# A change to a kernel

A Trainium2 kernel in raw Bass. Each change is traced through the code before it is run; then its result is given, and at the end why.

## The inputs

From the reference program:

~~~python
D_MODEL = 1024
BATCH = 1
SEQ = 1024
DEPTH = 1
MIX_WIDTH = 512
N_BRANCH = 4
MLA_HEADS = 8
QK_NOPE = 64
QK_ROPE = 32
V_HEAD = 64
Q_LORA = 384
KV_LORA = 256
ROPE_THETA = 10000.0
Q_BLOCK = 128
POOL_WINDOWS = (2, 4, 8, 16)
POOL_GROUP = MIX_WIDTH // 4
SSD_HEADS = 8
SSD_HEADDIM = 64
SSD_GROUPS = 2
SSD_STATE = 64
SSD_CHUNK = 128
CONV_WIDTH = 4
SSD_XBC = SSD_HEADS * SSD_HEADDIM + 2 * SSD_GROUPS * SSD_STATE
LRU_BLOCKS = 8
LRU_BLOCK = MIX_WIDTH // LRU_BLOCKS
LRU_C = 8.0
D_FF = 4 * D_MODEL
PLE_DIM = 256
EPS = 1e-6
SPLIT_SIZES = (Q_LORA, KV_LORA, QK_ROPE,
               MIX_WIDTH,
               MIX_WIDTH, SSD_XBC, SSD_HEADS,
               MIX_WIDTH, MIX_WIDTH,
               N_BRANCH * D_MODEL)
IN_COLS = sum(SPLIT_SIZES)
GRID_W = 64
CTX_LEN = 256
CHUNK = 64
GLA_HEADS = 4
GLA_DK = 64
GLA_DV = 128
GLA_GATE_RANK = 16
GLA_GATE_TAU = 16.0
RET_HEADS = 4
RET_DK = 128
RET_DV = 128
RET_GAMMA_EXP0 = 5
ROPE_BASE = 10000.0
N_EXPERTS = 16
EXPERT_FF = 1408
def setup_inputs(seed=0):
    out = dict(first_inputs(seed))
    for name, value in second_inputs(seed + 1).items():
        if name != "x":
            out[name + "_2"] = value
    return out
def setup_inputs(seed=0):
    import zlib
    import numpy as np
    out = dict(_drawn_inputs(seed))
    spreads = {}
    factors = {'q_norm': 8.0,
     'kv_norm': 8.0,
     'ssd_conv_b': 7.222,
     'lru_conv_b': 3.253,
     'lru_b_a': 64.0,
     'lru_b_i': 64.0,
     'g_ple': 7.845,
     'norm1_w_2': 4.745,
     'gla_gate_b_2': 5.283,
     'gla_norm_w_2': 8.0,
     'ret_norm_w_2': 8.0,
     'norm2_w_2': 6.914}
    for name, (base, spread) in spreads.items():
        noise = np.random.default_rng([zlib.crc32(name.encode()), seed]).standard_normal(out[name].shape)
        drawn = base * np.exp(spread * noise) if base else spread * noise
        out[name] = jnp.asarray(drawn.astype(out[name].dtype))
    for name, factor in factors.items():
        out[name] = (out[name] * factor).astype(out[name].dtype)
    return out
~~~

## The kernel

This version passes the check below. Parts that the changes do not touch are left out, as marked.

~~~python
from contextlib import ExitStack
import numpy as np
import concourse.bass as bass
from concourse import mybir
F32 = mybir.dt.float32
F32R = mybir.dt.float32r
I32 = mybir.dt.int32
U32 = mybir.dt.uint32
ALU = mybir.AluOpType
AF = mybir.ActivationFunctionType
AX = mybir.AxisListType
EPS = 1e-6
T = 1024
S = 1280
# ... lines 15 to 29 left out
class Count:
    def __init__(self):
        self.at, self.holder, self.strict = {}, {}, False
# ... lines 33 to 36 left out
    def bank(self, b, *event):
        was = self.holder.get(b, ("none",))
        self.holder[b] = event
# ... lines 40 to 43 left out
    def up(self, *event):
        self.n += self.by
        if event:
            self.count.at[event] = (self.sem, self.n)
        return self.sem, self.by
# ... lines 49 to 55 left out
    def wait_ge(self, sem, value):
        return self
    def then_inc(self, sem, by):
        return self
# ... lines 60 to 90 left out
def program(nc, I, out):
    ctx = ExitStack()
    on = Count()
# ... lines 94 to 120 left out
    bank = [ctx.enter_context(nc.psum_tensor(f"bank{i}", [128, 512], F32))[:, :] for i in range(8)]
# ... lines 122 to 128 left out
    def half(h):
        return slice(h * 512, h * 512 + 512)
# ... lines 131 to 138 left out
    res = sb("res", 8 * T)
    aq2 = sb("aq2", 2 * T)
    acq, ac2 = aq2[:, 0:T], aq2[:, T:2 * T]
# ... lines 142 to 146 left out
    XH, XL = sb("XH", 8 * T, F32R, c1), sb("XL", 8 * T, F32R, c1)
    first = on.first = sem("first").sem
    def xc(j):
        return res[:, j * T:(j + 1) * T]
# ... lines 151 to 161 left out
    N_OUT, N_FF, N_PLE, N_OUT2 = 92, 100, 132, N_IN2 + 29
    NT = len(tiles)
    w_raw = [dma_sem(f"w_raw{i}") for i in range(3)]
    w_hi, w_lo, w_used = sem("w_hi"), sem("w_lo"), sem("w_used")
    def w_load(e, n):
        if n >= NT:
            return
        src, K = tiles[n]
        if n >= 3:
            e.wait_ge(*on("w_lo", n - 3))
        e.dma_start(WR[:, n % 3 * 1024:n % 3 * 1024 + K * 128], src).then_inc(*w_raw[n % 3].up("w_raw", n))
    def w_split_hi(e, n):
# ... lines 174 to 177 left out
        if n >= 2:
            e.wait_ge(*on("w_used", n - 2))
        e.wait_ge(*on("w_raw", n))
        e.activation(hi, raw, AF.Copy).then_inc(*w_hi.up("w_hi", n))
    def w_split_lo(e, n):
# ... lines 183 to 187 left out
        e.tensor_tensor(WL[:, n % 2 * 1024:n % 2 * 1024 + m], raw, hi.bitcast(F32), ALU.subtract).then_inc(
            *w_lo.up("w_lo", n))
    def gemm_steps(e, n, x, a, b, bk, last, at_k=None):
# ... lines 191 to 202 left out
        mm.then_inc(*w_used.up("gemm", n, a))
        if last:
            on.at["w_used", n] = on.at["gemm", n, a]
    def gemm(*args):
        for _ in gemm_steps(*args):
            pass
    def rstd_pe(e, acc, n, banks, key):
        for h in range(0, n, 512):
            b, m = banks[h // 512], min(512, n - h)
            e.wait_ge(*on.bank(b, *key, "mean", h // 512))
            e.matmul(bank[b][:, 0:m], ones, acc[:, h:h + m], start=True, stop=True).then_inc(
                *pe_norm.up(*key, "sum", h // 512))
    def rstd_act(e, r, D, n, banks, key):
        if act_norm.n:
            e.wait_ge(*act_norm.now)
        e.activation(warm, cn("eps"), AF.Ln).then_inc(*act_norm.up())
        for h in range(0, n, 512):
            b, m = banks[h // 512], min(512, n - h)
            e.wait_ge(*on(*key, "sum", h // 512))
            e.activation(r[:, h:h + m], bank[b][:, 0:m], AF.Ln, scale=1.0 / D, bias=cn("eps")).then_inc(
                *act_norm.up(*key, "mean", h // 512))
        for h in range(0, n, 512):
            m = min(512, n - h)
            e.wait_ge(*on(*key, "mean", h // 512))
            e.activation(r[:, h:h + m], r[:, h:h + m], AF.Exp, scale=-0.5).then_inc(
                *act_norm.up(*key, "rstd", h // 512))
# ... lines 229 to 248 left out
    def first_pe(e):
        e.wait_ge(*on("par"))
        e.wait_ge(*on("a0.sum", 7))
        rstd_pe(e, acq, T, (0, 1), ("a0",))
    def first_act(e):
        for j in range(8):
            e.wait_ge(*on("x", j // 2))
            if j > 2:
                e.wait_ge(*on("a0.sum", j - 2))
            dst = acq if j == 0 else sq[:, j % 2 * T:j % 2 * T + T]
            e.activation(dst, xc(j), AF.Square).then_inc(*a0_act.up("a0.sq", j))
# ... lines 260 to 263 left out
        for h in range(2):
            for j in range(8):
                e.wait_ge(*on("a0.x", h, j))
                o = j * T + h * 512
                e.activation(XH[:, o:o + 512], xc(j)[:, half(h)], AF.Copy).then_inc(*a0_act.up("a0.hi", h, j))
        e.wait_ge(*on("par"))
        e.activation(cf, pr("cc", 0, 16), AF.Tanh, scale=0.5).then_inc(*a0_act.up("a0.cf"))
    def first_dve(e):
        for j in range(1, 8):
# ... lines 273 to 275 left out
            e.tensor_tensor(acq, acq, sq[:, j % 2 * T:j % 2 * T + T], ALU.add).then_inc(*a0_dve.up("a0.sum", j))
        def low(h, j):
            if j % 2 == 0:
                o = j * T + h * 512
                e.wait_ge(*on("a0.hi", h, j))
                e.tensor_tensor(XL[:, o:o + 512], xc(j)[:, half(h)], XH[:, o:o + 512].bitcast(F32),
                                ALU.subtract).then_inc(*a0_dve.up("a0.lo", h, j))
# ... lines 283 to 294 left out
    def first_pool(e):
        w_split_lo(e, 0)
        w_split_lo(e, 1)
        for h in range(2):
            for j in range(1, 8, 2):
                o = j * T + h * 512
                e.wait_ge(*on("a0.hi", h, j))
                e.tensor_tensor(XL[:, o:o + 512], xc(j)[:, half(h)], XH[:, o:o + 512].bitcast(F32),
                                ALU.subtract).then_inc(*a0_pool.up("a0.lo", h, j))
# ... lines 304 to 318 left out
    def inproj_act(e):
        for m in range(60):
            for h in range(2):
                if h == 0 or m >= 28:
                    e.wait_ge(*on("gemm", m, h * 512))
# ... lines 324 to 330 left out
    def inproj_dve(e):
        for m in range(60):
            for h in range(2):
                if h == 1 and m < 28:
                    e.wait_ge(*on("gemm", m, 512))
# ... lines 336 to 415 left out
    def attention_pe(e, st):
# ... lines 417 to 423 left out
        for s, key in enumerate(("q", "kv")):
            e.wait_ge(*on("mla.sum", s))
# ... lines 426 to 596 left out
        V = mla_dve
# ... lines 598 to 667 left out
        V = mla_dve
# ... lines 669 to 685 left out
        V = mla_dve
# ... lines 687 to 891 left out
        V = ssd_dve
# ... lines 893 to 961 left out
    def ssd_dve_(e, st):
        V = ssd_dve
# ... lines 964 to 973 left out
        e.tensor_tensor(deN, bank[7][:, 0:64], acN, ALU.subtract).then_inc(*V.up("ssd.de"))
# ... lines 975 to 1031 left out
    def ssd_pre_dve(e, h):
        V = ssd_dve
        g, i = h // 4, h % 2
        Lh, Mh = (a[:, i * T:(i + 1) * T] for a in LM[h // 2 % 2])
        for k in range(2):
# ... lines 1037 to 1039 left out
            for cc in range(4 * k, 4 * k + 4):
                e.tensor_scalar(Lh[:, cc * 128:cc * 128 + 128], bank[B_S[0][k]][:, cc % 4 * 128:cc % 4 * 128 + 128],
                                acN[:, cc * 8 + h:cc * 8 + h + 1], 0.0, ALU.subtract, ALU.min).then_inc(
# ... lines 1043 to 1132 left out
        V = lru_dve
# ... lines 1134 to 1222 left out
    def pool_dve(e, st):
        V = pl_dve
        for g in range(4):
# ... lines 1226 to 1240 left out
            e.tensor_tensor(d[:, 16:32], d[:, 16:32], rw[:, 16:32], ALU.subtract).then_inc(*V.up())
            e.scalar_tensor_tensor(d[:, 32:], cur[:, 32:], 1.0 / (2 << g), rw[:, 32:], ALU.mult, ALU.subtract).then_inc(
# ... lines 1243 to 1247 left out
    YH, YL = sb("YH", 8 * T, F32R, c2), sb("YL", 8 * T, F32R, c2)
# ... lines 1249 to 1254 left out
    br_act, br_dve, br_pool = sem("act_branch"), sem("dve_branch"), sem("pool_branch")
    ff_pe, ff_act, ff_dve, ff_pool = sem("pe_ff"), sem("act_ff"), sem("dve_ff"), sem("pool_ff")
# ... lines 1257 to 1270 left out
    rN = stg[:, T:2 * T]
# ... lines 1272 to 1282 left out
    def branch_sp(e):
# ... lines 1284 to 1287 left out
        for n in range(32):
            b, m = divmod(n, 8)
            w_load(e, 60 + n + 3)
# ... lines 1291 to 1298 left out
        for m in range(8):
            for h in range(2):
                if m:
                    e.wait_ge(*on("wo.ev", m - 1, h))
                e.dma_start(ac2[:, half(h)], I["xT"][m][:, half(h)]).then_inc(*d_xin[h].up("wo.x", m, h))
            if m < 5:
                w_load(e, N_OUT + m + 3)
# ... lines 1306 to 1310 left out
            e.wait_ge(*on("br.ylo", n - 4))
        e.dma_start(tj(yr, n % 4), D_y[n]).then_inc(*d_yin[n % 4].up("br.y", n))
    def branch_pe(e):
        for n in range(32):
            b, m = divmod(n, 8)
            off = b % 2 * 4 * T
            for h in range(2):
                bk = (2 * n + h) % 8
                e.wait_ge(*on.bank(bk, "br.ev", n, h))
                gemm(e, 60 + n, xs(T, off=off), h * 512, h * 512 + 512, bk, h == 1,
# ... lines 1321 to 1327 stand in the diff
    def branch_y_act(e, b, j):
        n = 4 * b + j
        o = (b % 2 * 4 + j) * T
        e.wait_ge(*on("br.y", n))
        if b > 1:
            e.wait_ge(*on("w_used", 60 + 8 * (b - 2) + 7))
        e.activation(XH[:, o:o + T], tj(yr, n % 4), AF.Copy).then_inc(*br_act.up("br.yhi", n))
    def branch_act(e):
        join(e, "pool")
# ... lines 1337 to 1339 left out
        for n in range(32):
            b, m = divmod(n, 8)
# ... lines 1342 to 1345 left out
        for h in range(2):
            for j in range(8):
                o = j * T + h * 512
                e.wait_ge(*on("br.acc", 24 + j, h))
                e.wait_ge(*on("w_used", 91))
                e.activation(XH[:, o:o + 512], mrg[:, o:o + 512], AF.Copy).then_inc(*br_act.up("wo.hi", h, j))
        e.wait_ge(*on("wo.lo", 1, 7))
        for m in range(8):
            if m < 6:
                w_split_hi(e, N_OUT + m + 2)
# ... lines 1356 to 1370 stand in the diff
        e.activation(YH[:, o:o + 512], xc(m)[:, half(h)], AF.Copy, scale=pr(gain, m)).then_inc(*A.up(nxt + ".hi", h, m))
    def next_lo(e, V, nxt, gain, m, h):
        o = m * T + h * 512
        e.wait_ge(*on(nxt + ".hi", h, m))
        e.scalar_tensor_tensor(YL[:, o:o + 512], xc(m)[:, half(h)], pr(gain, m), YH[:, o:o + 512].bitcast(F32),
                               ALU.mult, ALU.subtract).then_inc(*V.up(nxt + ".lo", h, m))
    def sum_sq_act(e, A, key, m, h):
        q = 2 * m + h
        e.wait_ge(*on(key + ".res", m, h))
        if m:
            if q >= 6:
                e.wait_ge(*on(key + ".q_free", q - 4))
            e.activation(q_slot(q), xc(m)[:, half(h)], AF.Square).then_inc(*A.up(key + ".sq", m, h))
        else:
            e.activation(acq[:, half(h)], xc(m)[:, half(h)], AF.Square).then_inc(*A.up(key + ".sq", m, h))
    def branch_dve(e):
        V = br_dve
        join(e, "pool")
        join(e, "inproj")
        def y_lo(b, j):
# ... lines 1391 to 1393 left out
            e.tensor_tensor(XL[:, o:o + T], tj(yr, n % 4), XH[:, o:o + T].bitcast(F32), ALU.subtract).then_inc(
# ... lines 1395 to 1397 left out
        for n in range(32):
            b, m = divmod(n, 8)
# ... lines 1400 to 1403 left out
            for h in range(2):
                bk = (2 * n + h) % 8
                dst = mrg[:, m * T + h * 512:m * T + h * 512 + 512]
                e.wait_ge(*on("gemm", 60 + n, h * 512))
                e.wait_ge(*on("br.g", n))
                e.scalar_tensor_tensor(g_[:, half(h)] if b else dst, g_[:, half(h)], 1.0, bank[bk][:, :], ALU.add,
                                       ALU.mult).then_inc(*V.up("br.ev", n, h))
# ... lines 1411 to 1414 left out
        def low(h, j):
            if j % 2 == 0:
                o = j * T + h * 512
                e.wait_ge(*on("wo.hi", h, j))
                e.tensor_tensor(XL[:, o:o + 512], mrg[:, o:o + 512], XH[:, o:o + 512].bitcast(F32),
                                ALU.subtract).then_inc(*V.up("wo.lo", h, j))
        for h in range(2):
            for j in range(8):
                low(h, j)
        for m in range(8):
# ... lines 1425 to 1447 stand in the diff
        if 2 <= q < 16:
            e.wait_ge(*on(key + ".sq", q // 2, q % 2))
            a = acq[:, half(q % 2)]
            e.tensor_tensor(a, a, q_slot(q), ALU.add).then_inc(*V.up(key + ".q_free", q))
            on.at[key + ".sum",] = on.at[key + ".q_free", q]
    def branch_pool(e):
        for n in range(32):
            w_split_lo(e, 62 + n)
        for h in range(2):
            for j in range(1, 8, 2):
                o = j * T + h * 512
                e.wait_ge(*on("wo.hi", h, j))
                e.tensor_tensor(XL[:, o:o + 512], mrg[:, o:o + 512], XH[:, o:o + 512].bitcast(F32),
                                ALU.subtract).then_inc(*br_pool.up("wo.lo", h, j))
        for m in range(6):
# ... lines 1463 to 1477 stand in the diff
        return -(-base[name] // 32) * 32
    def quarter(a, k):
        return a[:, k * 512:k * 512 + 512]
    YLf, XHf, XLf = (placed(f"{n}f", addr(n), 8 * T) for n in ("YL", "XH", "XL"))
    FACTOR_AT = {B11: range(4), B21: range(4, 8), T1: range(8, 12), B22: range(12, 16), T2: range(0, 8, 2),
                 T3: range(8, 16, 2), T4: range(1, 9, 2)}
    def FH(i, k):
        return quarter(XH if i in (T2, T3, T4) else YH, FACTOR_AT[i][k])
# ... lines 1486 to 1492 stand in the diff
                          placed("aqr", addr("aq2"), 2048, F32R))
    UH_ = [quarter(WH, 0), quarter(WH, 1), quarter(WRr, 0), quarter(WH, 2), quarter(WH, 3), quarter(aqr, 2)]
    UL_ = [quarter(WL, 0), quarter(WL, 1), quarter(WRr, 1), quarter(WL, 2), quarter(WL, 3), quarter(aqr, 3)]
    last_h, last_l = (quarter(XH, 15), quarter(aqr, 0)), (quarter(XL, 15), quarter(aqr, 1))
    US = [a11, a12, quarter(WRf, 1), quarter(WLf, 2), quarter(WLf, 3), s3_at, a22]
    UP_SUM = {2: (a21, a22, ALU.add), 3: (US[2], a11, ALU.subtract), 4: (a12, US[3], ALU.subtract),
              5: (a11, a21, ALU.subtract)}
    def UH(n, i):
        return last_h[n % 2] if i == 6 else UH_[i]
# ... lines 1502 to 1504 left out
    def rN_(h):
        return rN[:, half(h)]
    UP_OUT = ((0, 0), (0, 1), (1, 1), (1, 0))
    def up_slot_free(e, n, b):
        if n:
            e.wait_ge(*on("h.out", 2 * n - 2 + UP_OUT[b][0], UP_OUT[b][1]))
        else:
            e.wait_ge(*on("w_used", N_FF - 1))
    def up_load(e, n):
        for t in range(2):
            if n == 0:
                e.wait_ge(*on("w_lo", (97, 99)[t]))
            else:
                for i in (4, 5):
                    e.wait_ge(*on("up.sum", n - 1, i))
# ... lines 1520 to 1522 left out
    def up_unit_free(e, n, i):
        if i == 6:
            e.wait_ge(*(on("up.mm", n - 2, 6) if n > 1 else on("ff", "sum", 1) if n else on("w_used", N_FF - 1)))
        elif n:
            e.wait_ge(*on("up.mm", n - 1, i))
        else:
            e.wait_ge(*(on("w_used", 98), on("w_used", 98), on("w_lo", 98), on("w_used", 99), on("w_used", 99),
                        on("wo.ev", 7, 1))[i])
    def up_sum(e, n, i):
        p, q, op = UP_SUM[i]
        for t in range(2):
            e.wait_ge(*on("up.raw", n, t))
        if i == 5:
            e.wait_ge(*(on("up.lo", n - 1, 5) if n else on("w_used", N_FF - 1)))
        else:
            up_unit_free(e, n, i)
        if i in (3, 4):
            e.wait_ge(*on("up.sum", n, i - 1))
        e.tensor_tensor(US[i], p, q, op).then_inc(*ff_dve.up("up.sum", n, i))
    def up_hi(e, n, i):
        if i in UP_SUM:
            e.wait_ge(*on("up.sum", n, i))
        else:
            e.wait_ge(*on("up.raw", n, i // 6))
        if i in (0, 1, 5, 6):
            up_unit_free(e, n, i)
        e.activation(UH(n, i), US[i], AF.Copy).then_inc(*ff_act.up("up.hi", n, i))
    def up_lo(e, n, i):
        e.wait_ge(*on("up.hi", n, i))
        if i in (2, 3):
            e.wait_ge(*on("up.sum", n, i + 1))
        e.tensor_tensor(UL(n, i), US[i], UH(n, i).bitcast(F32), ALU.subtract).then_inc(*ff_pool.up("up.lo", n, i))
    def block_of(m, h):
        return ((B11, None), (B21, B22))[m // 4][h], m % 4
    def gain(m, h):
        return xc(m)[:, half(h)], pr("g_mlp", m)
    def block_hi(e, m, h):
        i, k = block_of(m, h)
        if i is None:
            factor_hi(e, T1, k)
            return
        x, g = gain(m, h)
        e.wait_ge(*on("wo.res", m, h))
        e.activation(FH(i, k), x, AF.Copy, scale=g).then_inc(*br_act.up("ff.phi", i, k))
    def block_lo(e, m, h):
        i, k = block_of(m, h)
        if i is None:
            e.wait_ge(*on("wo.res", k, 1))
            e.tensor_tensor(FS(T1, k), xc(k)[:, half(1)], xc(k)[:, half(0)], ALU.subtract).then_inc(
                *br_dve.up("ff.psum", T1, k))
            e.wait_ge(*on("ff.phi", T1, k))
            e.scalar_tensor_tensor(FL(T1, k), FS(T1, k), pr("g_mlp", k), FH(T1, k).bitcast(F32), ALU.mult,
                                   ALU.subtract).then_inc(*br_dve.up("ff.plo", T1, k))
            return
        x, g = gain(m, h)
        e.wait_ge(*on("ff.phi", i, k))
        e.scalar_tensor_tensor(FL(i, k), x, g, FH(i, k).bitcast(F32), ALU.mult, ALU.subtract).then_inc(
# ... lines 1580 to 1609 stand in the diff
        q, k = divmod(j, 8)
        if q == 0:
            e.wait_ge(*on("up.mm", 15, (0, 1, 2, 4)[k // 2]))
        elif q == 1:
            e.wait_ge(*on("up.mm", 15, 6))
            for o in UP_OUT:
                e.wait_ge(*on("h.out", 30 + o[0], o[1]))
        else:
            e.wait_ge(*on("w_used", N_FF + 8 * q - 9))
        for h in range(2):
            e.wait_ge(*on("h.out", j, h))
        e.dma_start(DS[q % 2][:, k * T:(k + 1) * T], D_f[j]).then_inc(*d_fin[k].up("h.in", j))
    def down_hi(e, j):
        q, k = divmod(j, 8)
        e.wait_ge(*on("h.in", j))
        e.activation(DH[q % 2][:, k * T:(k + 1) * T], DS[q % 2][:, k * T:(k + 1) * T], AF.Copy).then_inc(
            *ff_act.up("ff.fhi", j))
    def down_lo(e, s, j):
        q, k = divmod(j, 8)
# ... lines 1629 to 1634 stand in the diff
        t, h = UP_OUT[b]
        e.wait_ge(*on("up.sq", n, b))
        e.dma_start(D_f[2 * n + t][:, half(h)], c_slots[b]).then_inc(*d_hout[b].up("h.out", 2 * n + t, h))
    def ff_sp(e):
        up_load(e, 1)
        for n in range(15):
            if n:
                up_store(e, n - 1, 3)
            up_store(e, n, 0)
            if n < 14:
                up_load(e, n + 2)
            up_store(e, n, 1)
            up_store(e, n, 2)
        for t in (0, 2):
            for i in (4, 5):
                e.wait_ge(*on("up.sum", 15, i))
            for i in (0, 1, 6):
# ... lines 1652 to 1685 stand in the diff
                e.wait_ge(*on.bank(bk, "up.free", n, i))
                e.wait_ge(*on("up.lo", n, i))
                for k in range(4):
                    if n == 0:
                        e.wait_ge(*on("ff.plo", i, k))
                    whi, wlo = (w(n, i)[:, k * 128:k * 128 + 128] for w in (UH, UL))
                    xhi, xlo = FH(i, k), FL(i, k)
                    e.matmul(bank[bk][:, :], whi, xhi, start=k == 0, stop=False)
# ... lines 1694 to 1701 stand in the diff
                for i in range(2):
                    for h in range(2):
                        e.wait_ge(*on("ada.diag", i))
                        e.wait_ge(*on.bank(4 + 2 * i + h, "ada.ev", 47, i))
                        for k in range(4):
                            o = (4 * h + k) * 128
                            mm = e.matmul(bank[4 + 2 * i + h][:, k * 128:k * 128 + 128], ones, (ac2, acq)[i][:, o:o + 128],
                                          start=True, stop=True)
                        mm.then_inc(*ff_pe.up("ada.bc", i, h))
            for h in range(2):
                bk = (2 * t + h) % 4
                e.wait_ge(*on.bank(bk, "ff.ev", t, h))
                gemm(e, N_FF + t, xs(T, DH[q % 2], DL[q % 2]), h * 512, h * 512 + 512, bk, h == 1,
                     (lambda k: e.wait_ge(*on("ff.flo", 8 * q + k))) if m == 0 else None)
    def up_keep(e, n):
        e.wait_ge(*(on("up.ev", n - 1, 3) if n else on("w_used", N_FF - 1)))
        e.wait_ge(*on("up.mm", n, 0))
        e.activation(first_kept, bank[up_bank(n, 0)][:, :], AF.Copy).then_inc(*ff_act.up("up.free", n, 0))
    def up_square(e, n, b):
        e.wait_ge(*on("up.ev", n, b))
# ... lines 1722 to 1737 stand in the diff
                up_hi(e, n + 1, i)
            up_square(e, n, 0)
            up_hi(e, n + 1, 2)
            up_hi(e, n + 1, 3)
            up_square(e, n, 1)
            up_hi(e, n + 1, 4)
            up_square(e, n, 2)
            up_hi(e, n + 1, 5)
            up_square(e, n, 3)
        up_keep(e, 15)
        down_hi(e, 0)
# ... lines 1749 to 1768 stand in the diff
                    if t == 24 and h == 0:
                        e.wait_ge(*on("w_used", N_FF + 23))
                    next_hi(e, A, "ff", "ple", "g_ple", m, h)
# ... lines 1772 to 1782 stand in the diff
            def relu(b):
                e.wait_ge(*V.now)
                e.scalar_tensor_tensor(c_slots[b], c_slots[b], 0.0, rN_(UP_OUT[b][1]), ALU.max, ALU.mult).then_inc(
                    *V.up("up.ev", n, b))
            e.wait_ge(*on("up.mm", n, 1))
            e.wait_ge(*on("up.free", n, 0))
            e.wait_ge(*on("ff", "rstd", 1))
            up_slot_free(e, n, 0)
            e.tensor_tensor(c11, p1, first_kept, ALU.add).then_inc(*V.up("up.free", n, 1))
            relu(0)
            if n < 15:
                up_sum(e, n + 1, 2)
            else:
                down_lo(e, V, 0)
                down_lo(e, V, 1)
# ... lines 1798 to 1803 left out
            if n < 15:
                up_sum(e, n + 1, 3)
# ... lines 1806 to 1809 left out
            if n < 15:
                up_sum(e, n + 1, 4)
                up_sum(e, n + 1, 5)
            else:
                down_lo(e, V, 4)
                down_lo(e, V, 5)
# ... lines 1816 to 1829 left out
        for i in range(2):
            for k in range(8):
                e.tensor_scalar((ac2, acq)[i][:, k * 128:k * 128 + 128], ident, cf[:, 2 * k + i:2 * k + i + 1], None,
                                ALU.mult).then_inc(*V.up("ada.diag", i))
        for t in range(32):
            q, m = divmod(t, 8)
            a = list(ada_of(t))
            for h in range(2):
                for i in a[2 * h:2 * h + 2]:
                    ada_dve(e, i)
                rs = xc(m)[:, half(h)]
                e.wait_ge(*on("gemm", N_FF + t, h * 512))
                e.tensor_tensor(rs, rs, bank[(2 * t + h) % 4][:, :], ALU.add).then_inc(*V.up("ff.ev", t, h))
                if q == 3:
                    on.at["ff.res", m, h] = V.now
                    sum_sq_dve(e, V, "ff", m, h)
                    next_lo(e, V, "ple", "g_ple", m, h)
        sum_sq_dve(e, V, "ff", 8, 0)
# ... lines 1848 to 1851 left out
    def ada_dve(e, a):
        V = ff_dve
        raw = (ac2, acq)[a % 2]
        e.wait_ge(*on("ada", a))
        for i in range(2):
            to = mod[:, a, i:i + 1]
            for h in range(2):
                if a == 0:
                    e.wait_ge(*on("ada.bc", i, h))
                e.wait_ge(*V.now)
                e.tensor_tensor_reduce(quarter(stg, h), raw[:, half(h)], bank[4 + 2 * i + h][:, :], 1.0,
# ... lines 1863 to 1878 stand in the diff
        w_split_lo(e, N_FF)
        down_lo(e, ff_pool, 2)
# ... lines 1881 to 1888 stand in the diff
        e.dma_start(pT, I["pT"]).then_inc(*d_p.up("pT"))
        for t in range(len(PLE)):
            w_load(e, N_PLE + t + 3)
    def ple_bank(t, i):
        return (sum(8 if two else 2 for two, _ in PLE[:t]) + i) % 8
    def ple_pe(e):
        for t, (two, m) in enumerate(PLE):
            if two:
                gemm_p(e, t, m)
                continue
            for h in range(2):
                bk = ple_bank(t, h)
                e.wait_ge(*on.bank(bk, "ple.ev", m, h))
                gemm(e, N_PLE + t, xs(T, YH, YL), h * 512, h * 512 + 512, bk, h == 1,
                     (lambda k: e.wait_ge(*on("ple.lo", h, k))) if m == 0 else None)
                if m + h == 0:
                    norm_pe(e, NORM_PLE)
    def gemm_p(e, t, q):
        n = N_PLE + t
        e.wait_ge(*on("w_lo", n))
        e.wait_ge(*on("ple.plo", 3))
        for i in range(8):
            m, h = 4 * q + i // 2, i % 2
            bk = ple_bank(t, i)
            e.wait_ge(*on.bank(bk, "ple.pw", m, h))
            for k in range(2):
# ... lines 1915 to 1917 left out
                e.matmul(bank[bk][:, :], whi, xhi, start=k == 0, stop=False)
                e.matmul(bank[bk][:, :], whi, xlo, start=False, stop=False)
                mm = e.matmul(bank[bk][:, :], wlo, xhi, start=False, stop=k == 1)
            mm.then_inc(*w_used.up("ple.mm", m, h))
        on.at["w_used", n] = on.at["ple.mm", m, h]
    def ple_act(e):
        A = pl2_act
        rstd_act(e, rN, 1024, T, (6, 7), ("ple",))
# ... lines 1926 to 1929 left out
        def squares(m):
            for h in range(2):
                i = 2 * m + h
                e.wait_ge(*on("ple.res", m, h))
                if m:
                    if i > 2:
                        e.wait_ge(*on("ple.add", i - 1, 0))
                    e.activation(zs[:, half(0)], xc(m)[:, half(h)], AF.Square).then_inc(*A.up("ple.sq", i, 0))
                    if i > 2:
                        e.wait_ge(*on("ple.add", i - 1, 1))
                    e.activation(zs[:, half(1)], xc(m)[:, half(h)], AF.Square, scale=pr("g_final", m)).then_inc(
                        *A.up("ple.sq", i, 1))
                else:
                    e.activation(acq[:, half(h)], xc(m)[:, half(h)], AF.Square).then_inc(*A.up("ple.sq", i, 0))
                    e.activation(ac2[:, half(h)], xc(m)[:, half(h)], AF.Square, scale=pr("g_final", m)).then_inc(
                        *A.up("ple.sq", i, 1))
        for t, (two, m) in enumerate(PLE):
# ... lines 1947 to 1956 left out
            for h in range(2):
                e.wait_ge(*on("ple.ev", m, h))
# ... lines 1959 to 1962 left out
    def ple_dve(e):
        V = pl2_dve
        for h in range(4):
            e.wait_ge(*on("ple.phi", h))
            e.tensor_tensor(PL[:, half(h)], pT[:, half(h)], PH[:, half(h)].bitcast(F32), ALU.subtract).then_inc(
# ... lines 1968 to 1974 left out
        for t, (two, m) in enumerate(PLE):
            if two:
                continue
            for h in range(2):
                q = q_slot(h)
                e.wait_ge(*on("gemm", N_PLE + t, h * 512))
                e.wait_ge(*on("ple", "rstd", h))
                if m:
                    e.wait_ge(*on("ple.res", m - 1, h))
                e.tensor_tensor(q, bank[ple_bank(t, h)][:, :], rN[:, half(h)], ALU.mult).then_inc(*V.up("ple.ev", m, h))
            for h in range(2):
# ... lines 1986 to 1991 left out
                e.scalar_tensor_tensor(rs, q, 0.5, rs, ALU.mult, ALU.add).then_inc(*V.up("ple.res", m, h))
# ... lines 1993 to 2015 left out
        return sum(len(s) for s in SEG[:1 + max(1, *(order2.index(m) for m in ms))])
# ... lines 2017 to 2026 left out
    def in2_act(e):
        for n, s in IN2_UNITS:
            a, b = SEG[n][s]
            if s != 1:
                e.wait_ge(*on("gemm", N_IN2 + n, a))
# ... lines 2032 to 2038 left out
    def in2_dve(e):
        for n, s in IN2_UNITS:
            a, b = SEG[n][s]
            if s == 1:
                e.wait_ge(*on("gemm", N_IN2 + n, a))
# ... lines 2044 to 2063 left out
    def fin_sp(e, st):
# ... lines 2065 to 2071 left out
        for j in range(8):
# ... lines 2073 to 2076 left out
            e.dma_start(D_xb[j], xc(j)).then_inc(*d_xb[j % 4].up("xb_out", j))
    def fin_pe(e, st):
        e.wait_ge(*on("ple.sum"))
        rstd_pe(e, acq, T, (6, 7), ("fin",))
        for h in range(2):
            e.wait_ge(*on.bank(4 + h, "fin.msq", h))
            e.matmul(bank[4 + h][:, :], ones, ac2[:, half(h)], start=True, stop=True).then_inc(*f_pe.up("fin.sum2", h))
# ... lines 2084 to 2086 left out
        e.wait_ge(*on("cx.sum"))
# ... lines 2088 to 2092 left out
    CX_SQ = {3: (ac2[:, 0:512], 0, 512), 5: (ac2[:, 512:1024], 512, 1024), 7: (rc_[:, 0:512], 1024, 1536),
             9: (rc_[:, 512:768], 1536, 1792), 11: (stg2[:, 1024:1280], 1792, 2048)}
    def fin_act(e, st):
# ... lines 2096 to 2099 left out
        for h in range(2):
            e.wait_ge(*on("fin", "sum", h))
            e.activation(acq[:, half(h)], bank[6 + h][:, :], AF.Ln, scale=1.0 / 1024, bias=cn("eps")).then_inc(
# ... lines 2103 to 2109 left out
        for i in range(16):
# ... lines 2111 to 2115 left out
            if i in CX_SQ:
                e.wait_ge(*on("cx"))
                to, a, b = CX_SQ[i]
                e.activation(to, cx[:, a:b], AF.Square).then_inc(*A.up("cx.sq", a))
            if i in (13, 14):
                e.wait_ge(*on("fin", "mean", i - 13))
                e.activation(acq[:, half(i - 13)], acq[:, half(i - 13)], AF.Exp, scale=-0.5).then_inc(
# ... lines 2123 to 2132 left out
    def fin_dve(e, st):
        V = f_dve
# ... lines 2135 to 2143 left out
        def low(i):
            if i >= 0:
# ... lines 2146 to 2148 left out
                e.scalar_tensor_tensor(XL2[:, o:o + 512], hb_[:, i % 4 * 512:i % 4 * 512 + 512], mod[:, j, 0:1],
                                       XH2[:, o:o + 512].bitcast(F32), ALU.add, ALU.subtract).then_inc(
# ... lines 2151 to 2160 left out
        e.tensor_tensor(ac2[:, 0:512], ac2[:, 0:512], ac2[:, 512:1024], ALU.add).then_inc(*V.up())
        e.wait_ge(*V.now)
        e.tensor_tensor(ac2[:, 0:512], ac2[:, 0:512], rc_[:, 0:512], ALU.add).then_inc(*V.up())
        e.wait_ge(*V.now)
        e.tensor_tensor(rc_[:, 0:256], ac2[:, 0:256], ac2[:, 256:512], ALU.add).then_inc(*V.up())
# ... lines 2166 to 2168 left out
        e.tensor_tensor(rc_[:, 0:256], rc_[:, 0:256], stg2[:, 1024:1280], ALU.add).then_inc(*V.up("cx.sum"))
        st.upto("fin")
        st.upto("fin2")
        for j in range(8):
# ... lines 2173 to 2179 left out
            e.tensor_tensor(XL2[:, j * S + T:j * S + S], cj, XH2[:, j * S + T:j * S + S].bitcast(F32),
                            ALU.subtract).then_inc(*V.up("cx.lo", j))
        for j in range(8):
            st.upto("xb", j)
            e.scalar_tensor_tensor(xc(j), xc(j), pr("g_final", j), acq, ALU.mult, ALU.mult).then_inc(*V.up("xb", j))
# ... lines 2185 to 2436 left out
    def gla_dve_(e, st):
        V = gla_dve
        join(e, "fin")
        for rc in range(2):
# ... lines 2441 to 2446 left out
            for d in range(2):
# ... lines 2448 to 2452 left out
                e.tensor_tensor(gb_, gb_, gke, ALU.subtract).then_inc(*V.up())
# ... lines 2454 to 2466 left out
                e.tensor_tensor(v3(gke), bb, bb[:, :, eo:eo + 1].broadcast_to([128, 10, 128]), ALU.subtract).then_inc(
# ... lines 2468 to 2474 left out
                for J in range(4):
                    qJ = gJ[:, J * T:(J + 1) * T]
                    e.tensor_tensor(v3(qJ), bb[:, 0:8, :],
                                    bb[:, 0:8, 32 * J + ro:32 * J + ro + 1].broadcast_to([128, 8, 128]),
                                    ALU.subtract).then_inc(*V.up())
# ... lines 2480 to 2484 left out
                e.tensor_tensor(gkp.rearrange("p (m i) -> p m i", i=32), kb, kb[:, :, ro:ro + 1].broadcast_to([128, 32, 32]),
                                ALU.subtract).then_inc(*V.up())
# ... lines 2487 to 2569 left out
    def ret_load_sp(e, h, *names):
        i = h % 2
        M, D = rmem[i], d_ret[i]
# ... lines 2573 to 2786 left out
        V, M = ret_dve, rmem[h % 2]
# ... lines 2788 to 2796 left out
        V = ret_dve
# ... lines 2798 to 2872 left out
    def ret_states_dve(e, h):
        V, Ss = ret_dve, rmem[h % 2]["Ss"]
# ... lines 2875 to 2877 left out
        for n0, n in G8:
            for d in range(2):
                e.wait_ge(*on("ret.U", h, d, n0))
                for q in range(n0, n0 + n):
                    u_ = bank[d if n0 else 6 + d][:, (q - n0) * 128:(q - n0) * 128 + 128]
                    i0 = state_slot(d, q + 1, ORDERS[d][q + 1])
                    to = Ss[d][:, i0 * 128:i0 * 128 + 128]
                    if q == 0:
                        e.tensor_copy(to, u_).then_inc(*V.up())
# ... lines 2887 to 2896 left out
        V, M = ret_dve, rmem[h % 2]
# ... lines 2898 to 2931 left out
    def out2_sp(e):
        join(e, "ret")
        for j in range(8):
            e.wait_ge(*on("xb_out", j))
            e.dma_start(xc(j), D_xb[j]).then_inc(*d_xb2.up("out2.xb"))
# ... lines 2937 to 2939 left out
        e.dma_start(D_m5.rearrange("o (a b) -> (o a) b", a=8), ac2[0:8, 0:128]).then_inc(*d_m5.up("m5"))
# ... lines 2941 to 2957 left out
    def out2_pe(e):
# ... lines 2959 to 2962 left out
        for m in range(8):
            for h in range(2):
                bk = (2 * m + h) % 8
                e.wait_ge(*on.bank(bk, "out2.ev", m, h))
# ... lines 2967 to 2973 left out
        for j in range(8):
            for h in range(2):
                r4_ = slice(j % 4 * 32, j % 4 * 32 + 32)
                e.wait_ge(*on("out2.res", j, h))
                e.matmul(bank[2 + h][r4_, :], wrs[:, j * 32:j * 32 + 32], xc(j)[:, half(h)], start=j < 4,
                         stop=j > 4)
        e.wait_ge(*on("out2.sum"))
        for h in range(2):
            e.matmul(bank[2 + h][0:32, :], w9, acq[:, half(h)], start=False, stop=True).then_inc(*P.up("out2.lgp", h))
# ... lines 2983 to 3043 left out
    def out2_dve(e):
        V = o2_dve
# ... lines 3046 to 3053 left out
        e.tensor_copy(ac2[0:8, 0:128], bank[7][0:8, 0:128]).then_inc(*V.up("out2.m5"))
        w3 = wr_.rearrange("p (j e) -> p j e", e=16)
        e.memset(ac2[:, 256:512], 0.0).then_inc(*V.up())
# ... lines 3057 to 3067 left out
        for m in range(8):
            for h in range(2):
                rs = xc(m)[:, half(h)]
                e.wait_ge(*on("gemm", N_OUT2 + m, h * 512))
                e.wait_ge(*on("out2.xb"))
                e.scalar_tensor_tensor(rs, bank[(2 * m + h) % 8][:, :], mod[:, 16 + m, 0:1], rs, ALU.mult,
                                       ALU.add).then_inc(*V.up("out2.ev", m, h))
# ... lines 3075 to 3092 left out
        e.tensor_tensor(a3, a3, b3(mx, 16), ALU.subtract).then_inc(*V.up("out2.sub"))
# ... lines 3094 to 3115 left out
    def out2_lo(e, s, h, j):
        o = j * T + h * 512
        e.wait_ge(*on("out2.hi", h, j))
        e.tensor_tensor(XL3[:, o:o + 512], out2_in(j)[:, half(h)], XH3[:, o:o + 512].bitcast(F32), ALU.subtract).then_inc(
            *s.up("out2.lo", h, j))
    def out2_pool(e):
# ... lines 3122 to 3128 left out
        for j in range(8):
            e.tensor_tensor(tj(h2, j), xc(j), acq, ALU.mult).then_inc(*o2_pool.up("out2.x", j))
# ... lines 3131 to 3154 left out
    def e_lo(e, n):
        e.wait_ge(*on("e.hi", n))
        e.tensor_tensor(EL[n % NR], ER[n % NR], eh(n).bitcast(F32), ALU.subtract).then_inc(
# ... lines 3158 to 3298 left out
    def turn_x_dve(e, x):
        for q in range(2):
            o = x % 2 * 1024 + q * 512
            e.wait_ge(*on("x.hi", x, q))
            e.tensor_tensor(XEL[:, o:o + 512], bank[6 + q][:, :], XEH[:, o:o + 512].bitcast(F32), ALU.subtract).then_inc(
                *x_dve.up("x.lo", x, q))
    def turn_h_dve(e, x, q):
        cols, n = ht(q)
        e.wait_ge(*on("h.hi", x, q))
        e.tensor_tensor(HL[:, cols], bank[4 + q % 2][:, 0:n], HH[:, cols].bitcast(F32), ALU.subtract).then_inc(
# ... lines 3309 to 3317 left out
        V = x_dve
# ... lines 3319 to 3481 left out
    on.holder = {}
    on.strict = True
# ... lines 3484 to 3638 left out
    arrays, I = {}, {}
# ... lines 3640 to 3642 left out
        I[name] = nc.dram_tensor(f"in_{name}_dram", a.shape, _mybir.dt.from_np(a.dtype), kind="ExternalInput").ap()
# ... lines 3644 to 3647 left out
~~~

## The check

Each version is built for the chip and then run in the instruction-level simulator with its race detector on. The run must end, and the outputs must be finite and agree with the reference within bounds. A version can fail by a data race, a semaphore race, a deadlock, NaN or inf, wrong values, a read of memory that it has not written, or a refusal by the build. The simulator fills memory that was never written with NaN and refuses most reads of bytes that still belong to an earlier tile.

## Change 1, to the kernel above

~~~diff
--- before.py
+++ after.py
@@ -1321,7 +1321,7 @@
                      (lambda k: e.wait_ge(*on("br.ylo", 4 * b + k))) if m + h == 0 else None)
         for m in range(8):
             for h in range(2):
-                bk = (2 * m + h) % 8
+                bk = 4 + (2 * m + h) % 4
                 e.wait_ge(*on.bank(bk, "wo.ev", m, h))
                 gemm(e, N_OUT + m, xs(T), h * 512, h * 512 + 512, bk, h == 1,
                      (lambda k: e.wait_ge(*on("wo.lo", h, k))) if m == 0 else None)
@@ -1356,15 +1356,10 @@
             for h in range(2):
                 block_hi(e, m, h)
                 sum_sq_act(e, br_act, "wo", m, h)
+                if h == 0 and m in (4, 5):
+                    factor_b12(e, m - 4)
                 if m == 7 and h == 0:
-                    up_hi(e, 0, 0)
-                    up_hi(e, 0, 1)
-                    for k in range(4):
-                        factor_b12(e, k)
-                    up_hi(e, 0, 2)
-                    for k in range(3):
-                        factor_hi(e, T3, k)
-                        factor_hi(e, T2, k)
+                    first_factors_act(e)
     def next_hi(e, A, key, nxt, gain, m, h):
         o = m * T + h * 512
         e.wait_ge(*on(key + ".res", m, h))
@@ -1425,23 +1420,32 @@
             for h in range(2):
                 e.wait_ge(*on("gemm", N_OUT + m, h * 512))
                 e.wait_ge(*on("wo.x", m, h))
-                e.scalar_tensor_tensor(xc(m)[:, half(h)], bank[(2 * m + h) % 8][:, :], 0.5, ac2[:, half(h)],
+                e.scalar_tensor_tensor(xc(m)[:, half(h)], bank[4 + (2 * m + h) % 4][:, :], 0.5, ac2[:, half(h)],
                                        ALU.mult, ALU.add).then_inc(*V.up("wo.ev", m, h))
                 on.at["wo.res", m, h] = on.at["wo.ev", m, h]
                 if m == 7 and h == 1:
-                    for k in range(3):
-                        factor_sum(e, T4, k)
+                    up_sum(e, 0, 3)
+                    up_sum(e, 0, 4)
+                    factor_lo(e, T3, 2)
+                    factor_lo(e, T2, 2)
+                    for i in (T3, T2, T4):
+                        factor_sum(e, i, 3)
+                    factor_lo(e, T3, 3)
+                    factor_lo(e, T2, 3)
                 sum_sq_dve(e, V, "wo", m, h)
                 if m + h == 0:
                     e.wait_ge(*on("wo.lo", 1, 7))
                 block_lo(e, m, h)
-                if m == 7:
-                    if h == 0:
-                        up_sum(e, 0, 2)
-                    for k in (3,) if h else range(3):
-                        factor_sum(e, T3, k)
-                        factor_sum(e, T2, k)
-        factor_sum(e, T4, 3)
+                if m == 4 and h == 1:
+                    for i in (T3, T2, T4):
+                        factor_sum(e, i, 0)
+                if m == 5 and h == 1:
+                    factor_sum(e, T3, 1)
+                if m == 6 and h == 1:
+                    factor_sum(e, T2, 1)
+                    factor_sum(e, T4, 1)
+                if m == 7 and h == 0:
+                    first_factors_dve(e)
         sum_sq_dve(e, V, "wo", 8, 0)
     def sum_sq_dve(e, V, key, m, h, lag=1):
         q = 2 * m + h - lag
@@ -1463,15 +1467,18 @@
             w_split_lo(e, N_OUT + m + 2)
         up_lo(e, 0, 0)
         up_lo(e, 0, 1)
-        for k in range(3):
-            factor_lo(e, br_pool, T3, k)
     def norm_pe(e, key):
         e.wait_ge(*on(key[0] + ".sum"))
         rstd_pe(e, acq, T, (6, 7), (key[1],))
     NORM_FF, NORM_PLE = ("wo", "ff"), ("ff", "ple")
     B11, B21, T1, T2, B22, T3, T4 = range(7)
     def up_bank(n, i):
-        return (7 * n + i) % 8
+        return (6, 7, 2, 5, 3, 0, 4, 1)[(7 * n + i) % 8]
+    SUM_BANK = {T3: (0, 3, 0, 0), T2: (1, 4, 1, 4), T4: (2, 5, 3, 1)}
+    SUM_FREE = {(T3, 0): ("wo.ev", 2, 0), (T2, 0): ("wo.ev", 2, 0), (T4, 0): ("wo.ev", 2, 0), (T3, 1): ("wo.ev", 2, 0),
+                (T2, 1): ("wo.ev", 6, 0), (T4, 1): ("wo.ev", 6, 1), (T3, 2): ("ff.plo", T3, 0), (T2, 2): ("ff.plo", T2, 0),
+                (T4, 2): ("ff.plo", T3, 1), (T3, 3): ("ff.plo", T3, 2), (T2, 3): ("ff.plo", T2, 1),
+                (T4, 3): ("ff.plo", T2, 2)}
     def placed(name, addr, n, dt=F32):
         return nc.alloc_sbuf_tensor_at(name, [128, n], dt, offset=addr)[:, :]
     def addr(name):
@@ -1486,7 +1493,7 @@
     def FL(i, k):
         return quarter(XL if i in (T2, T3, T4) else YL, FACTOR_AT[i][k])
     def FS(i, k):
-        return quarter(XLf if i in (T2, T3, T4) else YLf, FACTOR_AT[i][k])
+        return bank[SUM_BANK[i][k]][:, :] if i in SUM_BANK else quarter(YLf, FACTOR_AT[i][k])
     first_kept, c_slots, s3_at = quarter(XHf, 9), [quarter(XHf, 11), *(quarter(XLf, k) for k in (9, 11, 13))], quarter(XHf, 13)
     a21, a22, a11, a12 = (quarter(WR, k) for k in range(4))
     WRr, WRf, WLf, aqr = (placed("WRr", addr("WR") + 8192, 1024, F32R), WR[:, 2048:3072], placed("WLf", addr("WL"), 2048),
@@ -1580,30 +1587,48 @@
             *br_dve.up("ff.plo", i, k))
     def factor_b12(e, k):
         x, g = gain(k, 1)
-        e.wait_ge(*on("gemm", N_OUT + 7, 0))
+        e.wait_ge(*on("wo.res", k, 1))
+        e.wait_ge(*on(*SUM_FREE[T3, k]))
         e.activation(FS(T3, k), x, AF.Copy, scale=g).then_inc(*br_act.up("ff.b12", k))
     def factor_sum(e, i, k):
-        m, h, to, op = {T3: (k + 4, 1, FS(T3, k), ALU.subtract), T2: (k, 0, FS(T3, k), ALU.add),
-                        T4: (k + 4, 0, FS(T2, k), ALU.subtract)}[i]
+        m, h, was, op = {T3: (k + 4, 1, T3, ALU.subtract), T2: (k, 0, T3, ALU.add), T4: (k + 4, 0, T2, ALU.subtract)}[i]
         x, g = gain(m, h)
         e.wait_ge(*on("wo.res", m, h))
-        if i == T3:
-            e.wait_ge(*on("ff.b12", k))
-        elif i == T2:
-            e.wait_ge(*on("ff.psum", T3, k))
-        else:
-            e.wait_ge(*on("ff.psum", T2, k))
-            e.wait_ge(*on("w_used", N_FF - 1))
-        e.scalar_tensor_tensor(FS(i, k), x, g, to, ALU.mult, op).then_inc(*br_dve.up("ff.psum", i, k))
+        e.wait_ge(*(on("ff.b12", k) if i == T3 else on("ff.psum", was, k)))
+        e.wait_ge(*on(*SUM_FREE[i, k]))
+        e.scalar_tensor_tensor(FS(i, k), x, g, FS(was, k), ALU.mult, op).then_inc(*br_dve.up("ff.psum", i, k))
     def factor_hi(e, i, k):
         e.wait_ge(*on("ff.psum", i, k))
+        if i in SUM_BANK:
+            e.wait_ge(*(on("w_used", N_FF - 1) if i == T4 else on("gemm", N_OUT + 7, 0)))
+            if i != T4:
+                e.wait_ge(*on("ff.psum", T2 if i == T3 else T4, k))
         scale = {"scale": pr("g_mlp", k)} if i == T1 else {}
         e.activation(FH(i, k), FS(i, k), AF.Copy, **scale).then_inc(*br_act.up("ff.phi", i, k))
-    def factor_lo(e, s, i, k):
+    def factor_lo(e, i, k):
         e.wait_ge(*on("ff.phi", i, k))
-        if i in (T2, T3):
-            e.wait_ge(*on("ff.psum", T4 if i == T2 else T2, k))
-        e.tensor_tensor(FL(i, k), FS(i, k), FH(i, k).bitcast(F32), ALU.subtract).then_inc(*s.up("ff.plo", i, k))
+        e.tensor_tensor(FL(i, k), FS(i, k), FH(i, k).bitcast(F32), ALU.subtract).then_inc(*br_dve.up("ff.plo", i, k))
+    def first_factors_act(e):
+        up_hi(e, 0, 0)
+        up_hi(e, 0, 1)
+        factor_hi(e, T3, 0)
+        factor_hi(e, T2, 0)
+        up_hi(e, 0, 2)
+        factor_hi(e, T3, 1)
+        factor_hi(e, T2, 1)
+        factor_b12(e, 2)
+        factor_hi(e, T3, 2)
+        factor_hi(e, T2, 2)
+        factor_b12(e, 3)
+    def first_factors_dve(e):
+        up_sum(e, 0, 2)
+        factor_lo(e, T3, 0)
+        factor_lo(e, T2, 0)
+        factor_lo(e, T3, 1)
+        factor_sum(e, T3, 2)
+        factor_sum(e, T2, 2)
+        factor_sum(e, T4, 2)
+        factor_lo(e, T2, 1)
     DH, DL = (YH, XH), (YL, XL)
     DS = (YLf, XLf)
     def down_load(e, j):
@@ -1629,6 +1654,9 @@
         e.wait_ge(*on("ff.fhi", j))
         e.tensor_tensor(DL[q % 2][:, k * T:(k + 1) * T], DS[q % 2][:, k * T:(k + 1) * T],
                         DH[q % 2][:, k * T:(k + 1) * T].bitcast(F32), ALU.subtract).then_inc(*s.up("ff.flo", j))
+    def down_at(t):
+        q, m = divmod(t, 8)
+        return range(8 * q + 8 + 2 * m, 8 * q + 10 + 2 * m) if q < 3 and m < 4 else ()
     def ada_of(t):
         return range((t - 2) * 48 // 22, (t - 1) * 48 // 22) if 2 <= t < 24 else range(0)
     def up_store(e, n, b):
@@ -1652,34 +1680,32 @@
                 e.wait_ge(*on("up.lo", 15, i))
             w_load(e, N_FF + t)
         up_store(e, 14, 3)
-        down_load(e, 0)
-        down_load(e, 1)
-        up_store(e, 15, 0)
-        down_load(e, 2)
-        down_load(e, 3)
+        for k in range(4):
+            down_load(e, k)
         e.wait_ge(*on("up.mm", 15, 2))
         w_load(e, N_FF + 1)
         down_load(e, 4)
         down_load(e, 5)
-        up_store(e, 15, 1)
+        up_store(e, 15, 0)
         down_load(e, 6)
         down_load(e, 7)
-        up_store(e, 15, 2)
-        up_store(e, 15, 3)
+        for b in range(1, 4):
+            up_store(e, 15, b)
         for a in range(2):
             ada_load(e, a)
         for t in range(32):
-            q, m = divmod(t, 8)
+            for j in down_at(t):
+                down_load(e, j)
+            w_load(e, N_FF + t + 3)
             for a in ada_of(t):
                 if a + 2 < 48:
                     ada_load(e, a + 2)
-            w_load(e, N_FF + t + 3)
-            if q < 3:
-                down_load(e, 8 * q + 8 + m)
     def ada_load(e, m):
         e.wait_ge(*(on("ada.ev", m - 2, 1) if m > 1 else on("ada.bc", 1, 1)))
         e.dma_start((ac2, acq)[m % 2], I["w_ada"][m]).then_inc(*d_ada[m % 2].up("ada", m))
     def ff_pe_(e):
+        for bk, i, k in ((2, T4, 0), (5, T4, 1), (3, T4, 2), (0, T3, 3), (4, T2, 3), (1, T4, 3)):
+            on.holder[bk] = "ff.plo", i, k
         for n in range(16):
             for i in range(7):
                 bk = up_bank(n, i)
@@ -1694,8 +1720,9 @@
                     e.matmul(bank[bk][:, :], whi, xlo, start=False, stop=False)
                     mm = e.matmul(bank[bk][:, :], wlo, xhi, start=False, stop=k == 3)
                 mm.then_inc(*ff_pe.up("up.mm", n, i))
-                if n + i == 0:
-                    norm_pe(e, NORM_FF)
+                if n == 0 and i == 3:
+                    e.wait_ge(*on("wo.sum"))
+                    rstd_pe(e, acq, T, (4, 0), ("ff",))
         for t in range(32):
             q, m = divmod(t, 8)
             if t == 1:
@@ -1722,16 +1749,13 @@
         e.activation(c_slots[b], c_slots[b], AF.Square).then_inc(*ff_act.up("up.sq", n, b))
     def ff_act_(e):
         A = ff_act
-        for k in range(3):
-            factor_hi(e, T4, k)
-        factor_hi(e, T3, 3)
-        factor_hi(e, T2, 3)
-        factor_hi(e, T4, 3)
-        up_hi(e, 0, 3)
-        up_hi(e, 0, 4)
+        for i in (3, 4):
+            up_hi(e, 0, i)
+        for i, k in ((T3, 3), (T2, 3), (T4, 0), (T4, 1), (T4, 2), (T4, 3)):
+            factor_hi(e, i, k)
         up_hi(e, 0, 6)
         up_hi(e, 0, 5)
-        rstd_act(e, rN, 1024, T, (6, 7), ("ff",))
+        rstd_act(e, rN, 1024, T, (4, 0), ("ff",))
         for n in range(15):
             up_keep(e, n)
             for i in (0, 1, 6):
@@ -1749,20 +1773,22 @@
         down_hi(e, 1)
         e.wait_ge(*on("up.mm", 15, 1))
         w_split_hi(e, N_FF)
+        down_hi(e, 2)
+        down_hi(e, 3)
         up_square(e, 15, 0)
-        for k in (2, 3, 4, 5):
-            down_hi(e, k)
+        down_hi(e, 4)
+        down_hi(e, 5)
         up_square(e, 15, 1)
+        down_hi(e, 6)
+        down_hi(e, 7)
+        up_square(e, 15, 2)
         e.wait_ge(*on("up.mm", 15, 4))
         w_split_hi(e, N_FF + 1)
-        for k in (6, 7):
-            down_hi(e, k)
-        up_square(e, 15, 2)
         up_square(e, 15, 3)
         for t in range(32):
             q, m = divmod(t, 8)
-            if q < 3:
-                down_hi(e, 8 * q + 8 + m)
+            for j in down_at(t):
+                down_hi(e, j)
             w_split_hi(e, N_FF + t + 2)
             if q == 3:
                 for h in range(2):
@@ -1772,11 +1798,11 @@
                     sum_sq_act(e, A, "ff", m, h)
     def ff_dve_(e):
         V = ff_dve
-        up_sum(e, 0, 3)
-        factor_lo(e, V, T2, 3)
-        up_sum(e, 0, 4)
+        factor_lo(e, T4, 0)
+        factor_lo(e, T4, 1)
         up_sum(e, 0, 5)
-        factor_lo(e, V, T3, 3)
+        factor_lo(e, T4, 2)
+        factor_lo(e, T4, 3)
         for n in range(16):
             p1, p2, p3, p4, p5, p6 = (bank[up_bank(n, i)][:, :] for i in range(1, 7))
             c11, c12, c22, c21 = c_slots
@@ -1863,16 +1889,8 @@
                                        to if h else pr("b_ada", a), ALU.mult, ALU.add, to).then_inc(
                     *V.up("ada.ev", a, i))
     def ff_pool_(e):
-        for k in range(3):
-            factor_lo(e, ff_pool, T2, k)
-        for i in (2, 3, 4):
+        for i in (2, 3, 4, 6, 5):
             up_lo(e, 0, i)
-        factor_lo(e, ff_pool, T4, 0)
-        factor_lo(e, ff_pool, T4, 1)
-        up_lo(e, 0, 6)
-        up_lo(e, 0, 5)
-        factor_lo(e, ff_pool, T4, 2)
-        factor_lo(e, ff_pool, T4, 3)
         for n in range(1, 16):
             for i in (0, 1, 6, 2, 3, 4, 5):
                 up_lo(e, n, i)
@@ -1881,8 +1899,8 @@
         down_lo(e, ff_pool, 3)
         w_split_lo(e, N_FF + 1)
         for t in range(32):
-            if t < 24:
-                down_lo(e, ff_pool, 8 + t)
+            for j in down_at(t):
+                down_lo(e, ff_pool, j)
             w_split_lo(e, N_FF + t + 2)
     def ple_sp(e):
         join(e, "ff")
~~~

### Trace

1. Hunks in order.
- `branch_pe`: output projection moves to banks 4..7, `4 + (2m+h) % 4`.
- `branch_act`: `factor_b12` 0 and 1 at m=4, 5 (h=0); `first_factors_act` at (7,0).
- `branch_dve`: matching bank; `factor_sum`/`factor_lo`/`up_sum` placed among the m steps.
- `branch_pool`: its `factor_lo` calls go.
- `up_bank` permuted to (6,7,2,5,3,0,4,1); new `SUM_BANK`, `SUM_FREE`; `FS` for T3, T2, T4 becomes PSUM.
- Factor helpers: new waits; `factor_lo` always increments `br_dve`.
- `down_at`: two down tiles per step for m<4; SP, ACT and Pool follow it.
- `ff_sp`, `ff_act_`, tail order of unit 15 changed.
- `ff_pe_`: holders of banks 0..5 preset; norm after product i=3, banks (4,0).
- `ff_dve_`, `ff_pool_`: factor work moved to DVE.

2. Projection banks. The last branch users are n=28 in banks 0,1, n=29 in 2,3, n=30 in 4,5, n=31 in 6,7. gemm(0,0) takes bank 4 and waits `br.ev` 30,0; gemm(2,0) waits `wo.ev` 0,0; gemm(7,1) takes bank 7 and waits `wo.ev` 5,1. DVE reads the same index. Last uses: bank 4 at (6,0), 5 at (6,1), 6 at (7,0), 7 at (7,1). Could the shorter ring stall? ACT's `w_split_hi(94+m)` waits for gemm(m,1), which needs `wo.ev`(m-2,1). To reach that, DVE needs ACT's steps up to (m-2,0), already issued. No cycle.

3. First writes into the sum banks. k=0: T3 bank 0, T2 bank 1, T4 bank 2. Does anything still own them? `factor_b12(0)` waits `("wo.ev", 2, 0)`, which DVE increments after every `br.ev`; the matmuls of banks 0..3 preceded those. T3,1 in bank 3 is the same. T2,1 in bank 4 waits `wo.ev` 6,0, T4,1 in bank 5 waits `wo.ev` 6,1, each bank's last projection use. Closed.

4. Reuse.
- Bank 0: T3 k=0, 2, 3. b12(2) waits plo(T3,0), b12(3) waits plo(T3,2). T2's read of the bank is earlier on DVE than that plo.
- Bank 1: T2,0, T2,2 (waits plo T2,0), T4,3 (waits plo T2,2; T4,2's read precedes it).
- Bank 3: T3,1, then T4,2 after plo(T3,1).
- Bank 4: T2,1, then T2,3 after plo(T2,1); T4,1's read is before it.
Each plo waits for phi, so ACT's read has ended too.

5. Can ACT and DVE be in one bank together? The Trainium skill's PSUM page makes even read against read a collision. DVE's T2 sum reads T3's bank, T4's sum reads T2's. `factor_hi` waits `ff.psum` of `T2 if i == T3 else T4`, so both reads have completed before ACT begins; `factor_lo` waits `ff.phi`. T4 has no later sum. b12 is awaited by T3's sum. No overlap remains.

6. Operands. `factor_sum` has x in SBUF, one PSUM tensor and a [P,1] pointer scalar, output fp32 PSUM. `factor_lo` has FS in PSUM and FH in SBUF. One PSUM tensor input each, 4-byte writes. Pool has no PSUM access, and no Pool `factor_lo` is left in the edited functions. T1 is outside `SUM_BANK`, keeps `YLf`, and its `factor_hi` adds no waits.

7. XH/XL destinations. FH(T2) is quarters 0,2,4,6 and FH(T3) 8,10,12,14: all h=0 columns. `factor_hi` waits gemm(99,0), the last h=0 reader. T4 takes odd quarters 1,3,5,7 and waits `w_used` 99. FL writes follow phi. s3_at (13), first_kept (9), c_slots (9,11,13 in XL; 11 in XH) and last (15) do not meet these quarters.

8. Deadlock at m=7. ACT (7,0): up_hi 0,1; hi T3,0; T2,0; up_hi 2; hi T3,1; T2,1; b12(2); hi T3,2; T2,2; b12(3). DVE (7,0): up_sum 2; lo T3,0; T2,0; T3,1; sums T3,2; T2,2; T4,2; lo T2,1.
- up_hi 2 needs up_sum 2, DVE's first.
- hi T3,1 needs psum T2,1, made at (6,1); hi T2,1 needs T4,1, also there.
- b12(2) needs plo T3,0; DVE's T3,2 sum needs b12(2), and ahead of it DVE waits only for phi T3,1, which ACT issues before b12(2).
- b12(3) needs plo T3,2, at DVE (7,1) after `wo.ev` 7,1 and up_sum 3,4, which need only PE and loads.

9. DVE (7,1) then waits phi T3,3 and T2,3, now in `ff_act_`. ACT reaches them through block_hi(7,1) (wo.res 7,1 done), sum_sq_act q=15 (q_free 11, made at DVE (6,0)), up_hi 3,4 (sums issued before). Would a barrier intervene between ACT's phases? `ff_act_` opens with work and no join in the printed lines; its caller is left out. On these lines all three k=3 sums precede the lows, so phi arrives. B22,3's phi and sq 7,0 are also issued earlier than these.

10. PE, n=0. Banks for i=0..6: 6,7,2,5,3,0,4. Preset holders are each bank's last sum: 2→T4,0, 5→T4,1, 3→T4,2, 0→T3,3, 4→T2,3, 1→T4,3; step 4 agrees. After i=3 the norm takes 4 and 0; i=5 waits mean 1, i=6 waits mean 0. ACT's `rstd_act` comes after up_hi 6 and 5; up_hi 5 needs up_sum 5, issued by DVE after lo T4,0 and T4,1, whose highs precede it on ACT. Products 0..3 need Pool's lows 0..3, which wait sums 3 and 4. `wo.sum` ends branch_dve. n=1, i=6 overwrites acq only after ("ff","sum",1). n=1, i=0 takes bank 1, holder T4,3. No loop.

11. n=15 uses indices 105..111 mod 8 = 1..7; each previous holder is an n=14 event, so up.mm 15,4 and 15,6 do not depend on n=15 evacuation. SP can therefore run down_load 4..7 before up_store(15,0..3). YL quarters for k=6,7 are B22, freed by up.mm 15,4. ACT: hi 0..3, sq0, hi 4,5, sq1, hi 6,7, sq2, sq3. DVE's printed down_lo 0,1 follow up.ev 15,0; 4,5 come later. Some DVE tail lines are left out; fhi 4,5 still precede sq1 and 6,7 still lie between sq1 and sq2, so waits for those highs keep their place relative to the squares.

12. Down loop. `down_at`: t=0 → 8,9; t=3 → 14,15; t=8 → 16,17; t=19 → 30,31; from t=20 empty. All of 8..31 once, in the same order on three engines. j=8 waits up.mm 15,6 and all h.out 30/31; those outs follow sq 15,3, after ACT's hi 0..7, so `d_fin[k]` has been waited for before its next increment. j=16 waits `w_used` N_FF+7. gemm 7 uses a weight SP loaded at t=4, split at iteration 5: no dependence on SP's t=8. ada_load now follows w_load(t+3), which waits w_lo(N_FF+t), made by Pool at t-2; ada.ev for earlier t was fed earlier. When three ada items share one t, the third load waits the first's event, which DVE can reach. Closed.

13. Semaphores. `br_dve` is incremented only by DVE, whose queue the Trainium skill calls strict FIFO, so T4's increments in `ff_dve_` keep one order. PLE norm still uses 6,7 through holders.

14. Weighing. The riskiest access is ACT reading T3/T2's PSUM bank beside DVE's sums; `e.wait_ge(*on("ff.psum", T2 if i == T3 else T4, k))` closes it. Residual risk lies in the left-out joins and tail of `ff_dve_`. The forecast is a pass.

Verdict before the run: it passes the check (chance of passing: 84 in 100).

### Result

The version passed the check. It also gave the right result on a Trainium2 chip.

## Why change 1 passed

A near version failed with a data race:

~~~text
PsumBankConflict: PSUM bank conflict (core 0): DVE READ(bank3) and the earlier Activation READ(bank3) both use PSUM bank 3, partitions 0-31, and nothing orders them: the earlier instruction is Activation instruction #653 and engine DVE is only synchronized with Activation instructions through #652.
Prior Instruction I-21448 : ACT Activation wait:S[w_used]>=199 out=[dt.float32r@XH_set+5120:[[8192, 128], [1, 512]]] in=[dt.float32@bank3_set:[[512, 128], [1, 512]], 0, 1, 0] func=ActivationFunctionType.Copy  update:S[act_branch]++1
[cut]
~~~

From that version to this one (the hunks that bear on the fault; 3 others are left out):

~~~diff
--- before.py
+++ after.py
@@ -1444,7 +1442,9 @@
                 if m == 5 and h == 1:
                     factor_sum(e, T3, 1)
+                if m == 6 and h == 1:
+                    factor_sum(e, T2, 1)
+                    factor_sum(e, T4, 1)
                 if m == 7 and h == 0:
                     first_factors_dve(e)
-        factor_sum(e, T4, 3)
         sum_sq_dve(e, V, "wo", 8, 0)
     def sum_sq_dve(e, V, key, m, h, lag=1):
@@ -1604,4 +1602,6 @@
         if i in SUM_BANK:
             e.wait_ge(*(on("w_used", N_FF - 1) if i == T4 else on("gemm", N_OUT + 7, 0)))
+            if i != T4:
+                e.wait_ge(*on("ff.psum", T2 if i == T3 else T4, k))
         scale = {"scale": pr("g_mlp", k)} if i == T1 else {}
         e.activation(FH(i, k), FS(i, k), AF.Copy, **scale).then_inc(*br_act.up("ff.phi", i, k))
@@ -1614,20 +1614,20 @@
         factor_hi(e, T3, 0)
         factor_hi(e, T2, 0)
+        up_hi(e, 0, 2)
         factor_hi(e, T3, 1)
-        up_hi(e, 0, 2)
+        factor_hi(e, T2, 1)
         factor_b12(e, 2)
-        factor_hi(e, T2, 1)
         factor_hi(e, T3, 2)
         factor_hi(e, T2, 2)
+        factor_b12(e, 3)
     def first_factors_dve(e):
         up_sum(e, 0, 2)
         factor_lo(e, T3, 0)
         factor_lo(e, T2, 0)
-        factor_sum(e, T2, 1)
         factor_lo(e, T3, 1)
-        factor_sum(e, T4, 1)
-        factor_lo(e, T2, 1)
         factor_sum(e, T3, 2)
         factor_sum(e, T2, 2)
+        factor_sum(e, T4, 2)
+        factor_lo(e, T2, 1)
     DH, DL = (YH, XH), (YL, XL)
     DS = (YLf, XLf)
~~~

The fragile place is ACT copying a sum out of a PSUM bank that DVE also reads for the next sum. `factor_sum` for T2 takes `FS(was, k)` with `was` = T3, and `factor_hi` for T3 reads the same bank. The passing version orders them in `factor_hi`: `e.wait_ge(*on("ff.psum", T2 if i == T3 else T4, k))`. DVE's later low also waits for `ff.phi`.

The near version lacked that wait. Its message names an ACT Copy from `bank3_set` to `XH_set+5120`. 5120/512 is quarter 10, so this is `factor_hi(e, T3, 1)`, since `SUM_BANK` puts T3,1 in bank 3. DVE knew ACT only through #652, likely the copy for T2,0 awaited by `factor_lo(e, T2, 0)`. The next DVE call there was `factor_sum(e, T2, 1)`, likely the read in conflict, as the DVE instruction is cut off. Here T2,1 and T4,1 are summed at m=6, h=1, and the ACT copies wait for the sums.

The deciding rule is in the message and on the Trainium skill's PSUM page: two engines may not access one bank and quadrant together, reads included. The page measured errors and mostly wrong data for such reads. The near version on a chip: not run.

The trace in hindsight. The forecast was right. Step 5 decided it, naming the very wait that the near version lacked.

Step 8 is false in "ahead of it DVE waits only for phi T3,1": `factor_lo` also waits for phi T3,0 and T2,0, both issued by ACT before `factor_b12(e, 2)`. Step 11 is false in "each previous holder is an n=14 event": the unit 15 product 0 has index 105, whose bank was last taken by index 97, n=13, i=6; only i=1..6 follow n=14. Step 11 also misplaces SP's calls in "run down_load 4..7 before up_store(15,0..3)": in `ff_sp` only `down_load` 4 and 5 come before `up_store(e, 15, 0)`, and 6 and 7 come after it. That store waits for the square of slot 0, which ACT issues after highs 0 to 3 alone, so no loop arises. The conclusions of both steps stand.

Steps 9 and 11 rested partly on left-out lines, the phase joins and DVE's tail. The passing run settles that no deadlock lies there in the simulator, and the correct chip result supports it.

To carry over. When intermediate sums move from SBUF into PSUM, list every read and write of each bank and quadrant by ACT and by DVE, and find what orders each such pair (here a semaphore wait), even where both only read.
